# A change to a kernel

A Trainium2 kernel in raw Bass. Each change is traced through the code before it is run; then its result is given, and at the end why.

## The inputs

From the reference program:

~~~python
D_MODEL = 1024
BATCH = 1
SEQ = 256
DEPTH = 1
HG_HEADS = 4
HG_DK = 128
HG_DV = 128
HG_KEY_WIDTH = HG_HEADS * HG_DK
HG_WIDTH = HG_HEADS * HG_DV
HG_CHUNK = 64
MB_HEADS = 8
MB_DH = 64
MB_WIDTH = MB_HEADS * MB_DH
MB_BLOCK = 256
MB_TOPK = 3
MB_QCHUNK = 16
REL_BUCKETS = 32
REL_MAX_DIST = 128
N_GROUPS = 4
EXPERTS_PER_GROUP = 8
N_EXPERTS = N_GROUPS * EXPERTS_PER_GROUP
TOP_K = 2
EXPERT_HIDDEN = 512
MOE_BLOCK = 128
DN_ALPHA = (2.0 * DEPTH) ** 0.25
DN_BETA = (8.0 * DEPTH) ** -0.25
NORM_EPS = 1e-5
IN_SIZES = (HG_KEY_WIDTH, HG_KEY_WIDTH, HG_WIDTH, HG_WIDTH, MB_WIDTH, MB_WIDTH, MB_WIDTH, D_MODEL, D_MODEL)
IN_COLS = sum(IN_SIZES)
DEPTH_2 = 2
FOX_HEADS = 8
FOX_HEAD_DIM = 64
DIFF_HEADS = 4
DIFF_HEAD_DIM = 64
DIFF_V_DIM = 2 * DIFF_HEAD_DIM
FOX_WIDTH = FOX_HEADS * FOX_HEAD_DIM
DIFF_WIDTH = DIFF_HEADS * DIFF_V_DIM
MIX_WIDTH = FOX_WIDTH + DIFF_WIDTH
D_FF = 2816
Q_BLOCK = 128
ROPE_THETA = 10000.0
FFN_RES_WEIGHT = 0.5
IN_COLS_2 = int(sum(IN_SPLITS))
def setup_inputs(seed=0):
    out = dict(first_inputs(seed))
    for name, value in second_inputs(seed + 1).items():
        if name != "x":
            out[name + "_2"] = value
    return out
def setup_inputs(seed=0):
    import zlib
    import numpy as np
    out = dict(_drawn_inputs(seed))
    spreads = {}
    factors = {'lb_logits': 3.875,
     'hg_norm_g': 2.798,
     'rel_bias': 3.114,
     'b_group': 4.058,
     'b_expert': 4.35,
     'ffn1_norm_2': 4.287,
     'lambda_q1_2': 4.528,
     'diff_subln_2': 17.005,
     'ffn2_norm_2': 5.815,
     'final_norm_2': 7.493,
     'mix_norm_2': 2.973,
     'lambda_q2_2': 3.714,
     'lambda_k2_2': 3.305}
    for name, (base, spread) in spreads.items():
        noise = np.random.default_rng([zlib.crc32(name.encode()), seed]).standard_normal(out[name].shape)
        drawn = base * np.exp(spread * noise) if base else spread * noise
        out[name] = __import__('jax').numpy.asarray(drawn.astype(out[name].dtype))
    for name, factor in factors.items():
        out[name] = (out[name] * factor).astype(out[name].dtype)
    return out
~~~

## The kernel

This version passes the check below. Parts that the changes do not touch are left out, as marked.

~~~python
import math
from contextlib import ExitStack
import numpy as np
# ... lines 4 to 9 stand in the diff
AX = mybir.AxisListType
P = 128
T = 256
TT = T // P
D = 1024
KB = D // P
# ... lines 16 to 18 left out
MB_HEADS = 8
DH = 64
BUCKETS = 32
# ... lines 22 to 24 left out
EXPERTS = GROUPS * PER_GROUP
ROUTED = GROUPS + EXPERTS
TOP_K = 2
LAYERS = 2
D_FF = 2816
CHUNKS = D_FF // P
EPS = 1e-5
ALPHA = 2.0 ** 0.25
NEG = -1e30
# ... lines 34 to 39 stand in the diff
T_BLOCKS = 36
FIRST_SLOTS = 16 + 6
EXPERT_SLOTS = 4
MOE_SLOTS = EXPERTS * EXPERT_SLOTS
MIX_AT = CHUNKS
FFN2_AT = MIX_AT + V_SLOTS + 8
LAYER_SLOTS = FFN2_AT + CHUNKS
LAYER_AT = FIRST_SLOTS + MOE_SLOTS
# ... lines 48 to 61 stand in the diff
ROWS = {"b_router": ROUTED, "forget": LAYERS * 8}
def offsets(widths):
    at, out = 0, {}
    for name, width in widths.items():
        out[name] = (at, width)
# ... lines 67 to 76 left out
class Chain:
# ... lines 78 to 83 left out
    def mark(self, instruction):
        instruction.then_inc(self.sem, 1)
        self.n += 1
# ... lines 87 to 93 left out
def program(nc, x_in, first_w, moe_w, layer_w, consts_in, late_in, iota_in, params_in, rows_in, b_v_in, out):
    ctx = ExitStack()
# ... lines 96 to 101 stand in the diff
                sems[name] = ctx.enter_context(nc.semaphore(name))
            return sems[name]
        c_at, c_n = offsets(CONSTS)
        late_at, late_n = offsets(LATE)
        p_at, p_n = offsets(PARAMS)
        l_at, l_n = offsets(LAYER_PARAMS)
        r_at, r_n = offsets(ROWS)
        consts = sb("consts", [P, c_n])
# ... lines 110 to 116 stand in the diff
        stat = sb("stat", [P, 4, T])
        vtok = sb("vtok", [P, TT, D])
        probs = sb("probs", [P, 4, TT, T])
        probs_t = sb("probs_t", [P, 2, TT, T])
        small = sb("small", [P, 4, 4, TT])
        meta = sb("meta", [1, 3 * EXPERTS], I32)
        lbs = sb("lbs", [P, 24])
        negb = sb("negb", [P, 4])
        lams = sb("lams", [P, 8])
        ffs = sb("ffs", [P, 6, TT, 8])
# ... lines 127 to 134 stand in the diff
                v = area[:, at:at + n]
                if len(shape) > 1:
                    names = "abcd"[:len(shape)]
# ... lines 138 to 144 stand in the diff
        q_hg, f_hg, g_hg, k_hg = one["q"], one["f"], one["g"], one["k"]
        mq, mk, gates, grow, bias = one["mq"], one["mk"], one["gates"], one["grow"], one["bias"]
# ... lines 147 to 158 left out
        iota = before_ys[:, 3 * TT * ASSIGNED:3 * TT * ASSIGNED + ASSIGNED]
        ys_tok = area[:, 0:ASSIGNED // P * D].rearrange("p (i n) -> p i n", i=ASSIGNED // P)
# ... lines 161 to 167 stand in the diff
        ps = [ctx.enter_context(nc.psum_tensor(f"bank{i}", [P, 512], F32)) for i in range(8)]
        ring_full = [S(f"ring_full{i}") for i in range(RING)]
        def const(name, parts=P):
            at, n = c_at[name]
            return consts[0:parts, at:at + n]
        def late(name):
            at, n = late_at[name]
            return three["late"][:, at:at + n]
        def param(name, i, n=1, parts=P):
            at = p_at[name][0] + i
            return params[0:parts, at:at + n]
# ... lines 179 to 181 left out
        def gain(name, b):
            at = l_at[name][0] + b
            return cur[:, at:at + 1]
        def halves(bank):
# ... lines 186 to 191 stand in the diff
        def _(sp):
            def fill(n, src):
                sp.dma_start(ring[:, n % RING, :], src).then_inc(ring_full[n % RING], 16)
            def slot_of(w, at):
                return w[bass.ds(at, 1)].rearrange("a p n -> (a p) n")
            sp.dma_start(x_t[:], x_in).then_inc(S("x_loaded"), 16)
            for n in range(FIRST_SLOTS + 2 * EXPERT_SLOTS):
                if n >= RING and n < FIRST_SLOTS + RING - LAG:
                    sp.wait_ge(S("slot_used"), n - RING + LAG + 1)
                elif n >= RING:
                    sp.wait_ge(S("logits_done"), 1)
                fill(n, first_w[n] if n < FIRST_SLOTS else moe_w[n - FIRST_SLOTS])
            sp.wait_ge(S("meta_ready"), 1)
            with sp.Fori(0, EXPERTS // 2 - 1) as pair:
                for half in range(2):
                    before = sp.value_load(meta[0:1, bass.ds(2 * EXPERTS + 2 * pair + half + 1, 1)],
                                           min_val=1, max_val=EXPERTS + ASSIGNED // WIN)
                    for i in range(EXPERT_SLOTS):
                        if i == 0:
                            sp.wait_ge(S("down_done"), before)
                        fill(FIRST_SLOTS + EXPERT_SLOTS * half + i,
# ... lines 213 to 228 stand in the diff
        def _(pool):
            own = Chain(pool, S("pool_own"))
# ... lines 231 to 244 left out
            src = bass.AP(tensor=copies.tensor, offset=P - 1, ap=[[rows_of - 1, P], [2 * T, MB_HEADS], [1, LOCAL]])
            pool.dma_start(bias, src).then_inc(S("bias_loaded"), 16)
# ... lines 247 to 265 left out
            pool.dma_start(iota, iota_in).then_inc(S("iota_loaded"), 16)
            pool.memset(xs[:, :, ASSIGNED:], 0.0).then_inc(S("xs_zero"), 1)
            pool.wait_ge(S("x_updates"), 2)
            pool.dma_start(three["late"], late_in).then_inc(S("late_loaded"), 16)
            own.restart()
            with pool.Fori(0, LAYERS) as layer:
                attention("layer", 8 + 16 * layer, 8 + 12 * layer)
                own.restart()
        @block.tensor
        def _(pe):
# ... lines 276 to 285 stand in the diff
                    m.then_inc(S("slot_used"), 1)
                return m
            def half(bank, i, parts=P):
                return ps[bank][0:parts, i * T:(i + 1) * T]
            def column_sums(bank, src):
# ... lines 291 to 293 left out
            def attention(kind, s0, o0):
# ... lines 295 to 334 left out
                for s in range(len(scores) + 2):
                    if s < len(scores):
                        score(s)
                    for o, (end, _) in enumerate(outs):
                        if end == s - 1:
# ... lines 340 to 349 stand in the diff
                pe.wait_ge(S(name), 16)
            pe.matmul(half(5, 0, 8), param("rel", 0, 8, BUCKETS), const("bucket", BUCKETS),
# ... lines 352 to 372 left out
            for u, (what, b) in enumerate(projection_units()):
                if u >= 4:
                    pe.wait_ge(S("proj_read"), u - 3)
                if what == "t":
                    for side in range(2):
                        first = (b + side) * KB + (V_SLOTS * PER_SLOT if b >= 12 else 0)
# ... lines 379 to 381 left out
                else:
                    slot = arrived(4 + b)
                    for j in range(TT):
                        for k in range(KB):
                            m = pe.matmul(half(u % 4, j), x_t[:, k, j * P:(j + 1) * P],
                                          ring[:, slot, k * VCOLS:(k + 1) * VCOLS], start=k == 0, stop=False)
                            if j == 0 and k == 0:
                                m.then_inc(S("slot_used"), 1)
                        last = pe.matmul(half(u % 4, j), ones[0:1, :], b_v[:, b * VCOLS:(b + 1) * VCOLS],
                                         start=False, stop=True)
                last.then_inc(S("proj_done"), 1)
# ... lines 393 to 410 left out
            pe.wait_ge(S("o_copied"), MB_HEADS)
# ... lines 412 to 426 left out
            for j in range(TT):
                out_ap = ps[2][:, j * ROUTED:(j + 1) * ROUTED]
# ... lines 429 to 473 left out
            with pe.Fori(0, EXPERTS // 2) as pair:
                for odd in range(2):
                    start = pe.value_load(meta[0:1, bass.ds(2 * pair + odd, 1)], min_val=0, max_val=ASSIGNED)
                    passes = pe.value_load(meta[0:1, bass.ds(EXPERTS + 2 * pair + odd, 1)], min_val=1, max_val=T // WIN)
                    before = pe.value_load(meta[0:1, bass.ds(2 * EXPERTS + 2 * pair + odd, 1)], min_val=0,
                                           max_val=EXPERTS + ASSIGNED // WIN)
                    n0 = FIRST_SLOTS + EXPERT_SLOTS * odd
# ... lines 481 to 486 left out
                    with pe.Fori(0, passes) as w:
# ... lines 488 to 494 left out
                        pe.wait_ge(S("hid_ready"), before + w + 1)
# ... lines 496 to 499 left out
                        last.then_inc(S("down_done"), 1)
# ... lines 501 to 514 left out
            last.then_inc(S("wide_done"), 1)
            pe.wait_ge(S("x_updates"), 2)
            column_sums(0, x_t)
            pe.wait_ge(S("sq_ready"), 2)
            column_sums(1, sq)
# ... lines 520 to 546 stand in the diff
                    gate_up(1)
                    down(0, first=True)
                    with pe.Fori(0, 2) as g:
                        for i in range(RING):
                            gate_up(2 + i, g)
                            down(1 + i, g)
                    for c in range(18, CHUNKS):
# ... lines 554 to 582 stand in the diff
                            m.then_inc(S("forget_done"), 1)
                    else:
# ... lines 585 to 593 stand in the diff
                    .then_inc(S("lam_done"), 1)
# ... lines 595 to 600 left out
                for r in range(4):
                    pe.wait_ge(S("proj_read"), FIRST_UNITS + LAYER_UNITS * layer + V_SLOTS + 4 + r + 1)
# ... lines 603 to 612 left out
                for h in range(4):
# ... lines 614 to 624 stand in the diff
            with eng.Fori(0, 2) as g:
                for i in range(RING):
                    body(2 + i, RING * g)
            for c in range(18, CHUNKS):
                body(c, 0)
        @block.scalar
        def _(act):
            own = Chain(act, S("act_own"))
            def root(name, value, out_ap, in_ap, told):
                act.wait_ge(S(name), value)
                act.activation(out_ap, in_ap, ACT.Sqrt).then_inc(S(told), 1)
            def squares(waited, value):
                act.wait_ge(S(waited), value)
                act.activation(sq[:], x_t[:], ACT.Square).then_inc(S("sq_ready"), 1)
            def attention(kind, s0, o0):
                scores, outs = attention_units(kind)
                for s in range(len(scores) + 2):
# ... lines 642 to 648 left out
                    for o, (end, _) in enumerate(outs):
                        if end == s - 2:
# ... lines 651 to 653 left out
                            act.copy(probs_t[:, o % 2, :, :], halves(2 + o % 2)).then_inc(S("turned_copied"), 1)
# ... lines 655 to 658 left out
            for u, (what, b0) in enumerate(projection_units()):
                act.wait_ge(S("proj_done"), u + 1)
                if what == "v":
                    m = act.copy(vtok[:, :, b0 * VCOLS:(b0 + 1) * VCOLS], halves(u % 4))
                for side in range(2 if what == "t" else 0):
                    b = b0 + side
                    src, by = ps[u % 4][:, side * T:(side + 1) * T], param("b_in", b)
# ... lines 666 to 700 left out
            for k in range(KB):
                act.wait_ge(S("gathered"), k + 1)
                act.copy(xs[:, k, 0:ASSIGNED], ps[4 + k % 4][:, :]).then_inc(S("xs_ready"), 1)
            act.wait_ge(S("meta_ready"), 1)
            with act.Fori(0, EXPERTS) as e:
                passes = act.value_load(meta[0:1, bass.ds(EXPERTS + e, 1)], min_val=1, max_val=T // WIN)
                before = act.value_load(meta[0:1, bass.ds(2 * EXPERTS + e, 1)], min_val=0,
                                        max_val=EXPERTS + ASSIGNED // WIN)
                with act.Fori(0, passes) as w:
                    act.wait_ge(S("up_done"), before + w + 1)
                    act.activation(two["sg"], ps[0][:, :], ACT.Silu).then_inc(S("moe_silu"), 1)
            for n in range(2 * (ASSIGNED // P)):
                act.wait_ge(S("ys_tok_done"), n + 1)
                i, k = n // 2, n % 2
                act.copy(ys_tok[:, i, k * 512:(k + 1) * 512], ps[2 * (i % 2) + k][:, :])\
# ... lines 716 to 736 stand in the diff
                        m = act.copy(vtok[:, :, u * VCOLS:(u + 1) * VCOLS], halves(u % 4))
                    else:
                        b = 2 * (u - V_SLOTS)
                        m = act.activation(qk[:, b:b + 2, :], halves(u % 4), ACT.Copy,
                                           scale=DH ** -0.5 if b % 8 < 4 else 1.0)
                    m.then_inc(S("proj_read"), 1)
                    if u == 1:
                        act.wait_ge(S("forget_shifted"), layer + 1)
# ... lines 745 to 760 stand in the diff
            tt, ts, stt = dve.tensor_tensor, dve.tensor_scalar, dve.scalar_tensor_tensor
            def over(a, n, where=1):
                v = a.unsqueeze(where)
                return v.to_broadcast([*v.shape[:where], n, *v.shape[where + 1:]])
# ... lines 765 to 809 left out
            def residual(value, x_by, by, told=True):
                dve.wait_ge(S("wide_done"), value)
                for b in range(4):
# ... lines 813 to 815 left out
                    else:
                        m = stt(xb, pb, by, xb, ALU.mult, ALU.add)
                m.then_inc(S("x_updates"), 1)
            def rms_stat(value, bank=0):
                dve.wait_ge(S("sum_ready"), 4 + value)
# ... lines 821 to 831 stand in the diff
                own(ts(stat[:, 0, :], ps[0][:, 0:T], 1.0 / D, None, ALU.mult))
                tt(x_t[:], x_t[:], over(stat[:, 0, :], KB), ALU.subtract).then_inc(S("centred"), 1)
                dve.wait_ge(S("sum_ready"), 2 * n)
                ts(stat[:, 1, :], ps[1][:, 0:T], 1.0 / D, EPS, ALU.mult, ALU.add).then_inc(S("var_ready"), 1)
# ... lines 836 to 845 left out
            tt(lbs[:, 8:12], l1, lbs[:, 0:4], ALU.subtract).then_inc(S("lb_shifted"), 1)
# ... lines 847 to 852 left out
            ts(lbs[:, 20:24], param("b_in", 12, 4), DH ** -0.5, None, ALU.mult).then_inc(S("lb_ready"), 1)
# ... lines 854 to 914 left out
            flat = stat[:, :, :].rearrange("p a t -> p (a t)").rearrange("p (h j t) -> p h j t", h=4, j=TT)
# ... lines 916 to 931 left out
            for j in range(KB):
# ... lines 933 to 935 left out
                tt(sq[:, j, :], sq[:, j, :], stat[:, j % 2, :], ALU.add).then_inc(S("mixed_ready"), 1)
# ... lines 937 to 945 left out
            top1, top2, den, w1, w2 = (routing[:, a:a + TT] for a in (616, 618, 620, 622, 624))
# ... lines 947 to 957 left out
            tt(shifted, lg, over(gmax, GROUPS, 2), ALU.subtract).then_inc(S("group_shifted"), 1)
# ... lines 959 to 968 left out
            tt(second, top2, top1, ALU.subtract).then_inc(S("second_shifted"), 1)
# ... lines 970 to 983 left out
            ts(passes, cnt, WIN + 0.5, 1.0, ALU.is_gt, ALU.add).then_inc(S("counts_ready"), 1)
            dve.wait_ge(S("starts_done"), 1)
            dve.tensor_copy(meta[:], ps[2][0:1, 128:128 + 3 * EXPERTS]).then_inc(S("meta_ready"), 1)
# ... lines 987 to 1009 left out
            with dve.Fori(0, EXPERTS) as e:
                start = dve.value_load(meta[0:1, bass.ds(e, 1)], min_val=0, max_val=ASSIGNED)
                passes_r = dve.value_load(meta[0:1, bass.ds(EXPERTS + e, 1)], min_val=1, max_val=T // WIN)
                before = dve.value_load(meta[0:1, bass.ds(2 * EXPERTS + e, 1)], min_val=0,
                                        max_val=EXPERTS + ASSIGNED // WIN)
                with dve.Fori(0, passes_r) as w:
                    at = nc.s_assert_within(start + WIN * w, 0, ASSIGNED,
                                            skip_runtime_bounds_check_because="it begins at an assigned token")
                    dve.wait_ge(S("moe_silu"), before + w + 1)
# ... lines 1019 to 1021 left out
                    dve.wait_ge(S("down_done"), before + w + 1)
                    for half in range(2):
                        m = dve.tensor_copy(ys[:, 4 * half:4 * half + 4, bass.ds(at, WIN)],
                                            ps[2 + half][:, :].rearrange("p (k n) -> p k n", k=4))
                    m.then_inc(S("ys_written"), 1)
            dve.memset(lams[:, 7:8], 0.0).then_inc(S("moe_done"), 1)
            residual(2, ALPHA, 1.0)
            layer_norm(2, "ln2_g", "ln2_b", "x_updates")
# ... lines 1030 to 1040 stand in the diff
                own.mark(dve.tensor_copy(cur[:, 0:l_n], params[:, bass.ds(p_at["layers"][0] + l_n * layer, l_n)]))
                own(dve.tensor_copy(cur[:, l_n:l_n + 2], consts[:, bass.ds(c_at["lam_init"][0] + 2 * layer, 2)]))
                at = l_at["lam"][0]
                for i in range(2):
# ... lines 1045 to 1060 stand in the diff
                own(stt(lams[:, 4:5], lams[:, 3:4], cur[:, l_n:l_n + 1], lams[:, 2:3], ALU.subtract, ALU.subtract))
                for r in range(4):
                    dve.wait_ge(S("rotated"), 4 * layer + r + 1)
                    pair = qk[:, 8 + 2 * r:10 + 2 * r, :]
                    turned = rotated[:, r % 2, :, :]
                    own.mark(tt(turned, halves(6 + r % 2), over(late("sin"), 2), ALU.mult))
# ... lines 1067 to 1072 stand in the diff
                m.then_inc(S("od_var_ready"), 1)
                dve.wait_ge(S("od_std_ready"), layer + 1)
# ... lines 1075 to 1087 stand in the diff
    bucket = np.arange(T, dtype=np.int64)
    half = BUCKETS // 2
    d = np.maximum(bucket, 1).astype(np.float32)
    log_part = half + (np.log(d / np.float32(half)) / np.float32(math.log(MAX_DIST / half))
# ... lines 1092 to 1102 left out
    tables = {
# ... lines 1104 to 1111 left out
    inv = (1.0 / (np.float32(10000.0) ** (np.arange(0, DH, 2, dtype=np.float32) / np.float32(DH)))).astype(np.float32)
    angle = np.concatenate([t.astype(np.float32)[:, None] * inv[None, :]] * 2, axis=1)
    causal = np.stack([np.where(t[None, :] <= (idx + j * P)[:, None], 0.0, NEG) for j in range(TT)], 1)
    late = {"cos": np.tile(np.cos(angle).T, (2, 1)), "sin": np.tile(np.sin(angle).T, (2, 1)),
# ... lines 1116 to 1122 stand in the diff
def flat(*parts):
    return np.concatenate([p.reshape(P, -1) for p in parts], axis=1)
def slots(a, n):
# ... lines 1126 to 1139 stand in the diff
    first = 0
    for name, n in (("q", 512), ("f", 512), ("v", 512), ("g", 512), ("mq", 512), ("mk", 512), ("mv", 512),
                    ("ga", 1024), ("gb", 1024)):
        at[name] = slice(first, first + n)
        first += n
    early, later = ("q", "f", "g"), ("mq", "mk", "ga", "gb")
# ... lines 1146 to 1155 left out
    layer_w = np.empty((LAYERS * LAYER_SLOTS, P, SLOT), np.float32)
    for n in range(LAYERS):
        at_n = n * LAYER_SLOTS
        for first, name in ((0, "ffn1"), (FFN2_AT, "ffn2")):
            gu, down = i[f"{name}_w_gate_up_2"][n], i[f"{name}_w_down_2"][n]
            gate, up = sub_blocks(gu[:, :D_FF]), sub_blocks(gu[:, D_FF:])
# ... lines 1162 to 1171 stand in the diff
    rel = np.zeros((P, MB_HEADS), np.float32)
    rel[:BUCKETS] = i["rel_bias"]
    per_layer = []
    for n in range(LAYERS):
        lam = np.zeros((P, 4), np.float32)
        for c, name in enumerate(("lambda_q1_2", "lambda_k1_2", "lambda_q2_2", "lambda_k2_2")):
            lam[:DH, c] = i[name][n]
        per_layer += [columns(i["ffn1_norm_2"][n]), columns(i["mix_norm_2"][n]), columns(i["ffn2_norm_2"][n]),
                      columns(i["diff_subln_2"][n]), lam]
    params = np.concatenate([
        b_in, columns(i["lb_logits"][0]), columns(i["lb_logits"][1]), columns(i["hg_norm_g"][0]),
        columns(i["ln1_g"][0]), columns(i["ln1_b"][0]), columns(i["ln2_g"][0]), columns(i["ln2_b"][0]),
        rel, columns(i["final_norm_2"]), *per_layer], axis=1)
    rows = np.concatenate([i["b_group"][0], i["b_expert"][0], i["forget_bias_2"].reshape(-1)])[None]
# ... lines 1186 to 1191 stand in the diff
    import concourse.bacc as bacc
    from concourse.bass_utils import run_bass_kernel_spmd
# ... lines 1194 to 1202 left out
~~~

## The check

Each version is built for the chip and then run in the instruction-level simulator with its race detector on. The run must end, and the outputs must be finite and agree with the reference within bounds. A version can fail by a data race, a semaphore race, a deadlock, NaN or inf, wrong values, a read of memory that it has not written, or a refusal by the build. The simulator fills memory that was never written with NaN and refuses most reads of bytes that still belong to an earlier tile.

## Change 1, to the kernel above

~~~diff
--- before.py
+++ after.py
@@ -4,6 +4,7 @@
 import concourse.bass as bass
 from concourse import mybir
 F32 = mybir.dt.float32
+F32R = mybir.dt.float32r
 I32 = mybir.dt.int32
 ALU = mybir.AluOpType
 ACT = mybir.ActivationFunctionType
@@ -34,6 +35,8 @@
 PER_SLOT = 24
 SLOT = PER_SLOT * P
 RING = 8
+RAW = (6, 7, 0, 1)
+PART_A = 16
 LAG = 2
 VCOLS = 256
 V_SLOTS = 4
@@ -48,14 +51,13 @@
 WIN = 128
 ASSIGNED = T * TOP_K
 ROUTER_AT = 8 * P
-FORGET_AT = KB * VCOLS
 FIRST_UNITS = 22
 LAYER_UNITS = 12
 LOCAL = T + P
 CONSTS = {"ident": P, "ones": P, "tri": P, "tri_strict": P, "rot": P, "band": SUB * SUB,
           "blk": P // SUB, "rev_group": GROUPS, "rev_expert": EXPERTS, "bucket": T,
           "lam_init": 2 * LAYERS}
-LATE = {"cos": T, "sin": T, "causal": TT * T}
+LATE = {"cos": T, "sin": T, "causal": TT * T, "forget": LAYERS * KB * 8}
 PARAMS = {"b_in": T_BLOCKS, "lb": 8, "hg_g": 4, "ln1_g": 8, "ln1_b": 8, "ln2_g": 8, "ln2_b": 8,
           "rel": 8, "final": 8, "layers": LAYERS * 29}
 LAYER_PARAMS = {"ffn1": 8, "mix": 8, "ffn2": 8, "subln": 1, "lam": 4}
@@ -96,6 +98,14 @@
     with ctx:
         def sb(name, shape, dt=F32):
             return ctx.enter_context(nc.sbuf_tensor(name, shape, dt))
+        def overlaid(name, shape, before, parts, after):
+            with nc.sbuf_tensor(name, shape, F32) as first:
+                pass
+            sb(f"{name}_before", [P, before])
+            later = [sb(part, [P, *s], F32R) for part, s in parts.items()]
+            if after:
+                sb(f"{name}_after", [P, after])
+            return first, *later
         sems = {}
         def S(name):
             if name not in sems:
@@ -110,7 +120,8 @@
         params = sb("params", [P, p_n])
         cur = sb("cur", [P, l_n + 2])
         rows = sb("rows", [1, r_n])
-        ring = sb("ring", [P, RING, SLOT])
+        ring, w_hi, w_lo = overlaid("ring", [P, RING, SLOT], 2 * SLOT,
+                                    {"w_hi": (2, SLOT), "w_lo": (2, SLOT)}, 2 * SLOT)
         x_t = sb("x_t", [P, KB, T])
         h_t = sb("h_t", [P, KB, T])
         sq = sb("sq", [P, KB, T])
@@ -127,8 +138,11 @@
         band = sb("band", [P, 8, SUB])
         decays = sb("decays", [P, 2, 4 * NSUB])
         AREA = 14336
-        area = sb("area", [P, AREA])
-        def carve(sizes):
+        SPLIT = 2 * (KB + 2) * T
+        area, h_hi, h_lo, hid_hi, hid_lo = overlaid(
+            "area", [P, AREA], AREA - SPLIT,
+            {"h_hi": (KB, T), "h_lo": (KB, T), "hid_hi": (2, T), "hid_lo": (2, T)}, 0)
+        def carve(sizes, limit=AREA):
             at, got = 0, {}
             for name, shape in sizes.items():
                 n = math.prod(shape)
@@ -138,7 +152,7 @@
                     v = v.rearrange(f"p ({' '.join(names)}) -> p {' '.join(names)}", **dict(zip(names, shape)))
                 got[name] = v
                 at += n
-            assert at <= AREA, at
+            assert at <= limit, at
             return got
         one = carve({"q": (4, T), "f": (4, T), "g": (4, T), "k": (4, T), "mq": (4, T), "mk": (4, T),
                      "gates": (16, T), "grow": (4, T), "bias": (MB_HEADS, LOCAL)})
@@ -161,7 +175,7 @@
         routing = probs[:, 0:2, :, :].rearrange("p r a t -> p (r a t)")
         counts_t = probs[0:EXPERTS, 2, :, :].rearrange("p a t -> p (a t)")
         three = carve({"qk": (16, T), "rot": (2, 2, T), "od": (4, T), "ncum": (T,), "sg": (2, T),
-                       "hid": (4, T), "late": (late_n,)})
+                       "hid": (2, T), "late": (late_n,)}, AREA - SPLIT)
         qk, od, ncum, rotated = three["qk"], three["od"], three["ncum"], three["rot"]
         scratch = nc.dram_tensor("bias_rows_dram", [8, 2 * T], F32, kind="Internal").ap()
         copies = nc.dram_tensor("bias_copies_dram", [P, MB_HEADS * 2 * T], F32, kind="Internal").ap()
@@ -186,6 +200,7 @@
             return ps[bank][:, :].rearrange("p (a t) -> p a t", a=2)
         def settled(eng):
             eng.sem_inc(S("waits_passed"), 1)
+        layer_full = [S(f"layer_full{i}") for i in range(len(RAW))]
         ones, ident = const("ones"), const("ident")
         block = ctx.enter_context(nc.Block())
         @block.sync
@@ -213,16 +228,16 @@
                              slot_of(moe_w, 2 * EXPERT_SLOTS * (pair + 1) + EXPERT_SLOTS * half + i))
             before = sp.value_load(meta[0:1, 3 * EXPERTS - 1:3 * EXPERTS], min_val=1,
                                    max_val=EXPERTS + ASSIGNED // WIN)
-            last = sp.value_load(meta[0:1, 2 * EXPERTS - 1:2 * EXPERTS], min_val=1, max_val=T // WIN)
-            sp.wait_ge(S("down_done"), before + last)
+            sp.wait_ge(S("down_done"), before)
             settled(sp)
-            with sp.Fori(0, LAYERS) as layer:
-                with sp.Fori(0, LAYER_SLOTS // RING) as g:
-                    for i in range(RING):
-                        sp.wait_ge(S("slot_used"),
-                                   FIRST_SLOTS - RING + LAG + 1 + i + LAYER_SLOTS * layer + RING * g)
-                        fill(LAYER_AT + i, slot_of(layer_w, LAYER_SLOTS * layer + RING * g + i))
-            sp.wait_ge(S("h_ready"), 3 * LAYERS + 1)
+            for i, place in enumerate(RAW):
+                sp.dma_start(ring[:, place, :], layer_w[i]).then_inc(layer_full[i], 16)
+            with sp.Fori(0, LAYERS * LAYER_SLOTS // len(RAW) - 1) as g:
+                for i, place in enumerate(RAW):
+                    sp.wait_ge(S("lo_ready"), 2 * len(RAW) * g + 2 * i + 2)
+                    sp.dma_start(ring[:, place, :], slot_of(layer_w, len(RAW) * (g + 1) + i))\
+                        .then_inc(layer_full[i], 16)
+            sp.wait_ge(S("h_made"), KB * (3 * LAYERS + 1))
             sp.dma_start(out, h_t[:]).then_inc(S("stored"), 16)
             sp.wait_ge(S("stored"), 16)
         @block.gpsimd
@@ -276,10 +291,10 @@
             def arrived(n, more=0):
                 pe.wait_ge(ring_full[n % RING], 16 * (n // RING + 1) + 16 * more)
                 return n % RING
-            def sub_product(out_ap, n0, i, moving, more=0, **flags):
+            def sub_product(out_ap, n0, i, moving, **flags):
                 n = n0 + i // PER_SLOT
                 if i % PER_SLOT == 0:
-                    arrived(n, more)
+                    arrived(n)
                 at = i % PER_SLOT * P
                 m = pe.matmul(out_ap, ring[:, n % RING, at:at + P], moving, **flags)
                 if i % PER_SLOT == 0:
@@ -340,10 +355,10 @@
                             turn(o)
                         if end == s - 2:
                             values(o)
-            def out_product(n0, first, src, more=0):
+            def out_product(n0, first, src):
                 for j in range(KB):
                     for k in range(KB):
-                        last = sub_product(half(4 + j // 2, j % 2), n0, first + j * KB + k, src[:, k, :], more,
+                        last = sub_product(half(4 + j // 2, j % 2), n0, first + j * KB + k, src[:, k, :],
                                            start=k == 0, stop=k == KB - 1)
                 last.then_inc(S("wide_done"), 1)
             for name in ("consts_loaded", "params_loaded", "rows_loaded", "b_v_loaded", "x_loaded"):
@@ -520,27 +535,46 @@
             def norm_sum(value):
                 pe.wait_ge(S("sq_ready"), 2 + value)
                 column_sums(0, sq)
+            def product(out_ap, a_hi, a_lo, b_hi, b_lo, start, stop, **flags):
+                first = pe.matmul(out_ap, a_hi, b_hi, start=start, stop=False, **flags)
+                pe.matmul(out_ap, a_hi, b_lo, start=False, stop=False, **flags)
+                return first, pe.matmul(out_ap, a_lo, b_hi, start=False, stop=stop, **flags)
+            def weight_product(out_ap, q, at, b_hi, b_lo, start, stop, **flags):
+                return product(out_ap, w_hi[:, q % 2, at:at + P], w_lo[:, q % 2, at:at + P], b_hi, b_lo,
+                               start, stop, **flags)
             with pe.Fori(0, LAYERS) as layer:
-                turns = LAYER_SLOTS // RING * layer
-                def swiglu(at, f):
+                def part_ready(q, part, g=0):
+                    pe.wait_ge(S("lo_ready"), 2 * LAYER_SLOTS * layer + 2 * q + (1 if part == "A" else 2) + 16 * g)
+                def streamed(out_ap, q0, i, k, last):
+                    q = q0 + i // PER_SLOT
+                    if i % PER_SLOT in (0, PART_A):
+                        part_ready(q, "A" if i % PER_SLOT == 0 else "B")
+                    m0, m = weight_product(out_ap, q, i % PER_SLOT * P, h_hi[:, k, :], h_lo[:, k, :],
+                                           start=k == 0, stop=k == KB - 1)
+                    if i % PER_SLOT == 0:
+                        m0.then_inc(S("a_begun"), 1)
+                    if last:
+                        m.then_inc(S(last), 1)
+                def swiglu(at, f, norm):
                     def gate_up(c, g=0):
-                        slot = arrived(LAYER_AT + at + c, turns + g)
+                        part_ready(at + c, "A", g)
                         pe.wait_ge(S("hid_made"), 2 * CHUNKS * layer + f * CHUNKS + c + 1 + 8 * g)
                         for side in range(2):
                             for k in range(KB):
-                                w = (side * KB + k) * P
-                                m = pe.matmul(half(c % 4, side), ring[:, slot, w:w + P], h_t[:, k, :],
-                                              start=k == 0, stop=k == KB - 1)
+                                if c == 0 and side == 0:
+                                    norm_block(norm, k)
+                                m0, m = weight_product(half(c % 4, side), at + c, (side * KB + k) * P, h_hi[:, k, :],
+                                                       h_lo[:, k, :], start=k == 0, stop=k == KB - 1)
                                 if side == 0 and k == 0:
-                                    m.then_inc(S("slot_used"), 1)
+                                    m0.then_inc(S("a_begun"), 1)
                         m.then_inc(S("gate_up_done"), 1)
                     def down(c, g=0, first=False, last=False):
-                        slot = (LAYER_AT + at + c) % RING
+                        part_ready(at + c, "B", g)
                         pe.wait_ge(S("hid_made"), 2 * CHUNKS * layer + f * CHUNKS + c + 5 + 8 * g)
                         for j in range(KB):
-                            w = (2 * KB + j) * P
-                            m = pe.matmul(half(4 + j // 2, j % 2), ring[:, slot, w:w + P], three["hid"][:, c % 4, :],
-                                          start=first and j % 2 == 0, stop=last, skip_group_check=True)
+                            _, m = weight_product(half(4 + j // 2, j % 2), at + c, (2 * KB + j) * P,
+                                                  hid_hi[:, c % 2, :], hid_lo[:, c % 2, :],
+                                                  start=first and j % 2 == 0, stop=last, skip_group_check=True)
                         if last:
                             m.then_inc(S("wide_done"), 1)
                     gate_up(0)
@@ -554,29 +588,34 @@
                         gate_up(c)
                         down(c - 1)
                     down(CHUNKS - 1, last=True)
+                def norm_block(norm, k):
+                    pe.wait_ge(S("h_ready"), KB * 3 * layer + KB * (norm - 1) + k + 1)
                 norm_sum(3 * layer + 1)
-                pe.wait_ge(S("h_ready"), 3 * layer + 1)
-                swiglu(0, 0)
+                swiglu(0, 0, 1)
                 norm_sum(3 * layer + 2)
-                pe.wait_ge(S("h_ready"), 3 * layer + 2)
                 for u in range(LAYER_UNITS):
                     if u >= 4:
                         pe.wait_ge(S("proj_read"), FIRST_UNITS + LAYER_UNITS * layer + u - 3)
                     if u < V_SLOTS:
-                        slot = arrived(LAYER_AT + MIX_AT + u, turns)
+                        part_ready(MIX_AT + u, "A")
+                        side = (MIX_AT + u) % 2
                         for j in range(TT):
+                            tokens = slice(j * P, (j + 1) * P)
                             for k in range(KB):
-                                m = pe.matmul(half(u % 4, j), h_t[:, k, j * P:(j + 1) * P],
-                                              ring[:, slot, k * VCOLS:(k + 1) * VCOLS], start=k == 0, stop=k == KB - 1)
+                                if u == 0 and j == 0:
+                                    norm_block(2, k)
+                                cols = slice(k * VCOLS, (k + 1) * VCOLS)
+                                m0, m = product(half(u % 4, j), h_hi[:, k, tokens], h_lo[:, k, tokens],
+                                                w_hi[:, side, cols], w_lo[:, side, cols], start=k == 0, stop=k == KB - 1)
                                 if j == 0 and k == 0:
-                                    m.then_inc(S("slot_used"), 1)
+                                    m0.then_inc(S("a_begun"), 1)
                         m.then_inc(S("proj_done"), 1)
                         if u == 0:
                             for j in range(TT):
                                 for k in range(KB):
-                                    at = FORGET_AT + k * 8
+                                    at = late_at["forget"][0] + k * 8
                                     pe.matmul(ps[4][:, j * 8:j * 8 + 8], h_t[:, k, j * P:(j + 1) * P],
-                                              ring[:, slot, at:at + 8], start=k == 0, stop=False)
+                                              three["late"][:, bass.ds(at + KB * 8 * layer, 8)], start=k == 0, stop=False)
                                 m = pe.matmul(ps[4][:, j * 8:j * 8 + 8], ones[0:1, :],
                                               rows[0:1, bass.ds(r_at["forget"][0] + 8 * layer, 8)],
                                               start=False, stop=True)
@@ -585,9 +624,8 @@
                         for side in range(2):
                             b = 2 * (u - V_SLOTS) + side
                             for k in range(KB):
-                                last = sub_product(half(u % 4, side), LAYER_AT + MIX_AT + V_SLOTS, b * KB + k,
-                                                   h_t[:, k, :], turns, start=k == 0, stop=k == KB - 1)
-                        last.then_inc(S("proj_done"), 1)
+                                streamed(half(u % 4, side), MIX_AT + V_SLOTS, b * KB + k, k,
+                                         "proj_done" if side == 1 and k == KB - 1 else None)
                 pe.wait_ge(S("lam_ready"), layer + 1)
                 pe.wait_ge(S("forget_shifted"), layer + 1)
                 pe.matmul(ps[4][:, 256:258], ones[0:DH, :], lams[0:DH, 0:2], start=True, stop=True)\
@@ -614,11 +652,16 @@
                     m = pe.matmul(half(6 + h // 2, h % 2), ones, sq[:, h, :], start=True, stop=True)
                 m.then_inc(S("od_sum_ready"), 1)
                 pe.wait_ge(S("mix_in_ready"), layer + 1)
-                out_product(LAYER_AT + MIX_AT + V_SLOTS, 16 * KB, h_t, turns)
+                for j in range(KB):
+                    for k in range(KB):
+                        streamed(half(4 + j // 2, j % 2), MIX_AT + V_SLOTS, (16 + j) * KB + k, k,
+                                 "wide_done" if j == k == KB - 1 else None)
                 norm_sum(3 * layer + 3)
-                pe.wait_ge(S("h_ready"), 3 * layer + 3)
-                swiglu(FFN2_AT, 1)
+                swiglu(FFN2_AT, 1, 3)
             norm_sum(3 * LAYERS + 1)
+        MIX_STEPS = {u: [MIX_AT + u + 1] for u in range(V_SLOTS)}
+        for s in range(1, 6):
+            MIX_STEPS.setdefault(V_SLOTS + s * PER_SLOT // 16 - 1, []).append(MIX_AT + V_SLOTS + s)
         def over_chunks(eng, body):
             body(0, 0)
             body(1, 0)
@@ -716,21 +759,44 @@
                     .then_inc(S("ys_tok_copied"), 1)
             squares("centred", 2)
             root("var_ready", 2, stat[:, 2, :], stat[:, 1, :], "std_ready")
-            def norm(value):
+            def norm(value, split=True):
                 squares("x_updates", 2 + value)
                 root("var_ready", 2 + value, stat[:, 2, :], stat[:, 1, :], "std_ready")
+                for b in range(KB if split else 0):
+                    act.wait_ge(S("h_made"), KB * (value - 1) + b + 1)
+                    settled(act)
+                    act.copy(h_hi[:, b, :], h_t[:, b, :]).then_inc(S("h_hi_ready"), 1)
+            def hi_part(layer, q, part, more=0, counts=1):
+                lo, hi = (0, PART_A * P) if part == "A" else (PART_A * P, SLOT)
+                if part == "A":
+                    act.wait_ge(layer_full[q % 4], 16 * (LAYER_SLOTS // 4) * layer + 16 * (q // 4 + 1) + 4 * more)
+                settled(act)
+                act.copy(w_hi[:, q % 2, lo:hi], ring[:, RAW[q % 4], lo:hi]).then_inc(S("hi_ready"), counts)
+            def split_step(layer, q, more=0):
+                act.wait_ge(S("a_begun"), LAYER_SLOTS * layer + q + 1 + more)
+                token_major = MIX_AT <= q < MIX_AT + V_SLOTS
+                if not token_major:
+                    hi_part(layer, q, "B", more)
+                if q < LAYER_SLOTS - 1:
+                    hi_part(layer, q + 1, "A", more, 2 if token_major else 1)
             def swiglu(layer, f):
+                at = FFN2_AT * f
                 def gate(c, more):
                     n = 2 * CHUNKS * layer + CHUNKS * f + c + more
                     act.wait_ge(S("gate_up_done"), n + 1)
                     act.wait_ge(S("hid_made"), n + 3)
                     act.activation(three["sg"][:, c % 2, :], ps[c % 4][:, 0:T], ACT.Silu).then_inc(S("silu_done"), 1)
+                    if c < CHUNKS - 1:
+                        split_step(layer, at + c + 1, more)
+                split_step(layer, at)
                 over_chunks(act, gate)
             own.restart()
             with act.Fori(0, LAYERS) as layer:
+                hi_part(layer, 0, "A")
                 norm(3 * layer + 1)
                 swiglu(layer, 0)
                 norm(3 * layer + 2)
+                split_step(layer, MIX_AT)
                 for u in range(LAYER_UNITS):
                     act.wait_ge(S("proj_done"), FIRST_UNITS + LAYER_UNITS * layer + u + 1)
                     if u < V_SLOTS:
@@ -745,16 +811,24 @@
                         own(act.activation(ffs[:, 2, :, :], ffs[:, 1, :, :], ACT.Exp))
                         act.activation(ffs[:, 4, :, :], ffs[:, 2, :, :], ACT.Ln, bias=1.0)\
                             .then_inc(S("forget_log"), 1)
+                    for q in MIX_STEPS.get(u, ()):
+                        split_step(layer, q)
                 act.wait_ge(S("lam_done"), layer + 1)
                 act.activation(lams[:, 2:4], ps[4][:, 256:258], ACT.Exp).then_inc(S("lam_exp"), 1)
                 attention("layer", 8 + 16 * layer, 8 + 12 * layer)
                 act.wait_ge(S("o_copied"), 8 + 12 * layer + 12)
                 act.activation(sq[:, 0:4, :], od[:], ACT.Square).then_inc(S("od_sq_ready"), 1)
+                act.copy(h_hi[:, 0:4, :], h_t[:, 0:4, :]).then_inc(S("fox_hi_ready"), 1)
                 root("od_var_ready", layer + 1, sq[:, 4:8, :], sq[:, 4:8, :], "od_std_ready")
+                act.wait_ge(S("diff_made"), layer + 1)
+                settled(act)
+                act.copy(h_hi[:, 4:8, :], h_t[:, 4:8, :]).then_inc(S("diff_hi_ready"), 1)
+                split_step(layer, MIX_AT + V_SLOTS + 6)
+                split_step(layer, MIX_AT + V_SLOTS + 7)
                 norm(3 * layer + 3)
                 swiglu(layer, 1)
                 own.restart()
-            norm(3 * LAYERS + 1)
+            norm(3 * LAYERS + 1, split=False)
         @block.vector
         def _(dve):
             own = Chain(dve, S("dve_own"))
@@ -821,11 +895,29 @@
                 ts(stat[:, 1, :], ps[bank][:, 0:T], 1.0 / D, EPS, ALU.mult, ALU.add).then_inc(S("var_ready"), 1)
                 dve.wait_ge(S("std_ready"), 2 + value)
                 own(dve.reciprocal(stat[:, 3, :], stat[:, 2, :]))
-            def norm(value, gain_of):
+            def norm(value, gain_of, split=True):
                 rms_stat(value)
-                for b in range(KB):
-                    m = stt(h_t[:, b, :], x_t[:, b, :], gain_of(b), stat[:, 3, :], ALU.mult, ALU.mult)
-                m.then_inc(S("h_ready"), 1)
+                for b in range(KB + 1):
+                    if b < KB:
+                        stt(h_t[:, b, :], x_t[:, b, :], gain_of(b), stat[:, 3, :], ALU.mult, ALU.mult)\
+                            .then_inc(S("h_made"), 1)
+                    if split and b:
+                        dve.wait_ge(S("h_hi_ready"), KB * (value - 1) + b)
+                        settled(dve)
+                        tt(h_lo[:, b - 1, :], h_t[:, b - 1, :], h_hi[:, b - 1, :].bitcast(F32), ALU.subtract)\
+                            .then_inc(S("h_ready"), 1)
+            def lo_part(layer, q, part, more=0, counts=1):
+                lo, hi = (0, PART_A * P) if part == "A" else (PART_A * P, SLOT)
+                dve.wait_ge(S("hi_ready"), 2 * LAYER_SLOTS * layer + 2 * q + (1 if part == "A" else 2) + 2 * more)
+                settled(dve)
+                tt(w_lo[:, q % 2, lo:hi], ring[:, RAW[q % 4], lo:hi], w_hi[:, q % 2, lo:hi].bitcast(F32),
+                   ALU.subtract).then_inc(S("lo_ready"), counts)
+            def split_step(layer, q, more=0):
+                token_major = MIX_AT <= q < MIX_AT + V_SLOTS
+                if not token_major:
+                    lo_part(layer, q, "B", more)
+                if q < LAYER_SLOTS - 1:
+                    lo_part(layer, q + 1, "A", more, 2 if token_major else 1)
             def layer_norm(n, g, b, told):
                 dve.wait_ge(S("x_updates"), n)
                 dve.wait_ge(S("sum_ready"), 2 * n - 1)
@@ -1030,11 +1122,24 @@
             dve.sem_inc(S("hid_made"), 4)
             dve.wait_ge(S("late_loaded"), 16)
             def swiglu(layer, f):
+                at = FFN2_AT * f
                 def hidden(c, more):
                     n = 2 * CHUNKS * layer + CHUNKS * f + c + more
+                    hid = three["hid"][:, c % 2, :]
                     dve.wait_ge(S("silu_done"), n + 1)
-                    tt(three["hid"][:, c % 4, :], three["sg"][:, c % 2, :], ps[c % 4][:, T:2 * T], ALU.mult)\
+                    dve.wait_ge(S("hid_made"), n + 3)
+                    settled(dve)
+                    tt(hid, three["sg"][:, c % 2, :], ps[c % 4][:, T:2 * T], ALU.mult).then_inc(S("hid_whole"), 1)
+                    dve.wait_ge(S("hid_whole"), n + 1)
+                    settled(dve)
+                    dve.tensor_copy(hid_hi[:, c % 2, :], hid).then_inc(S("hid_hi_made"), 1)
+                    dve.wait_ge(S("hid_hi_made"), n + 1)
+                    settled(dve)
+                    tt(hid_lo[:, c % 2, :], hid, hid_hi[:, c % 2, :].bitcast(F32), ALU.subtract)\
                         .then_inc(S("hid_made"), 1)
+                    if c < CHUNKS - 1:
+                        split_step(layer, at + c + 1, more)
+                split_step(layer, at)
                 over_chunks(dve, hidden)
             own.restart()
             with dve.Fori(0, LAYERS) as layer:
@@ -1045,16 +1150,21 @@
                     m = tt(lams[0:DH, i:i + 1], cur[0:DH, at + 2 * i:at + 2 * i + 1],
                            cur[0:DH, at + 2 * i + 1:at + 2 * i + 2], ALU.mult)
                 m.then_inc(S("lam_ready"), 1)
+                lo_part(layer, 0, "A")
                 norm(3 * layer + 1, lambda b: gain("ffn1", b))
                 swiglu(layer, 0)
                 residual(3 + 3 * layer, 1.0, 0.5)
                 norm(3 * layer + 2, lambda b: gain("mix", b))
+                split_step(layer, MIX_AT)
                 dve.wait_ge(S("forget_done"), layer + 1)
                 z = ffs[:, 0, :, :]
                 own(dve.tensor_copy(z, ps[4][:, 0:TT * 8].rearrange("p (j n) -> p j n", j=TT)))
                 stt(ffs[:, 1, :, :], z, -1.0, z, ALU.mult, ALU.min).then_inc(S("forget_shifted"), 1)
+                split_step(layer, MIX_AT + 1)
                 dve.wait_ge(S("forget_log"), layer + 1)
                 stt(ffs[:, 5, :, :], z, 0.0, ffs[:, 4, :, :], ALU.min, ALU.subtract).then_inc(S("log_f_ready"), 1)
+                for q in range(MIX_AT + 2, MIX_AT + V_SLOTS + 6):
+                    split_step(layer, q)
                 dve.wait_ge(S("cum_done"), layer + 1)
                 ts(ncum[0:8, :], ps[5][0:8, 0:T], -1.0, None, ALU.mult).then_inc(S("ncum_ready"), 1)
                 dve.wait_ge(S("lam_exp"), layer + 1)
@@ -1067,6 +1177,9 @@
                     own(tt(pair, pair, over(late("cos"), 2), ALU.mult))
                     tt(pair, pair, turned, ALU.add).then_inc(S("rope_done"), 1)
                 attention("layer", 8 + 16 * layer, 8 + 12 * layer)
+                dve.wait_ge(S("fox_hi_ready"), layer + 1)
+                settled(dve)
+                own.mark(tt(h_lo[:, 0:4, :], h_t[:, 0:4, :], h_hi[:, 0:4, :].bitcast(F32), ALU.subtract))
                 dve.wait_ge(S("od_sum_ready"), layer + 1)
                 for i in range(2):
                     m = ts(sq[:, 4 + 2 * i:6 + 2 * i, :], halves(6 + i), 1.0 / P, EPS, ALU.mult, ALU.add)
@@ -1075,13 +1188,19 @@
                 own(dve.reciprocal(sq[:, 4:8, :], sq[:, 4:8, :]))
                 own(tt(od, od, sq[:, 4:8, :], ALU.mult))
                 ts(h_t[:, 4:8, :], od, gain("subln", 0), cur[:, l_n + 1:l_n + 2], ALU.mult, ALU.mult)\
+                    .then_inc(S("diff_made"), 1)
+                dve.wait_ge(S("diff_hi_ready"), layer + 1)
+                settled(dve)
+                tt(h_lo[:, 4:8, :], h_t[:, 4:8, :], h_hi[:, 4:8, :].bitcast(F32), ALU.subtract)\
                     .then_inc(S("mix_in_ready"), 1)
+                split_step(layer, MIX_AT + V_SLOTS + 6)
+                split_step(layer, MIX_AT + V_SLOTS + 7)
                 residual(4 + 3 * layer, 1.0, 1.0)
                 norm(3 * layer + 3, lambda b: gain("ffn2", b))
                 swiglu(layer, 1)
                 residual(5 + 3 * layer, 1.0, 0.5)
                 own.restart()
-            norm(3 * LAYERS + 1, lambda b: param("final", b))
+            norm(3 * LAYERS + 1, lambda b: param("final", b), split=False)
 def constant_tables():
     idx = np.arange(P)
     t = np.arange(T)
@@ -1116,7 +1235,7 @@
             "causal": causal.reshape(P, -1)}
     iota = np.tile(np.arange(ASSIGNED), (P, 1))
     pack = lambda names, of: np.concatenate([np.asarray(of[n], np.float32) for n in names], axis=1)
-    return pack(CONSTS, tables), pack(LATE, late), iota.astype(np.float32)
+    return pack(CONSTS, tables), pack(("cos", "sin", "causal"), late), iota.astype(np.float32)
 def sub_blocks(w):
     k, n = w.shape
     return w.reshape(k // P, P, n // P, P).transpose(1, 2, 0, 3)
@@ -1126,14 +1245,15 @@
     full = np.zeros((P, n * SLOT), np.float32)
     full[:, :a.shape[1]] = a
     return full.reshape(P, n, SLOT).transpose(1, 0, 2)
-def token_major(w, more=()):
+def token_major(w):
     out = []
     for v in range(w.shape[1] // VCOLS):
         part = w[:, v * VCOLS:(v + 1) * VCOLS].reshape(KB, P, VCOLS).transpose(1, 0, 2)
-        out.append(slots(flat(part, *(more if v == 0 else ())), 1))
+        out.append(slots(flat(part), 1))
     return np.concatenate(out)
 def columns(v):
     return v.reshape(-1, P).T
+FORGET = slice(3 * MB_HEADS * DH, 3 * MB_HEADS * DH + 8)
 def layouts(i):
     w, b = i["w_in"][0], i["b_in"][0]
     at = {}
@@ -1162,10 +1282,9 @@
             for c in range(CHUNKS):
                 layer_w[at_n + first + c] = flat(gate[:, c], up[:, c], down[c * P:(c + 1) * P])
         w2 = i["w_in_2"][n]
-        fq, fk, fv, ff, dq, dk, dv = np.split(w2, np.cumsum([512, 512, 512, 8, 512, 512]), axis=1)
-        forget = ff.reshape(KB, P, 8).transpose(1, 0, 2)
+        fq, fk, fv, _, dq, dk, dv = np.split(w2, np.cumsum([512, 512, 512, 8, 512, 512]), axis=1)
         m = at_n + MIX_AT
-        layer_w[m:m + V_SLOTS] = token_major(np.concatenate([fv, dv], axis=1), (forget,))
+        layer_w[m:m + V_SLOTS] = token_major(np.concatenate([fv, dv], axis=1))
         layer_w[m + V_SLOTS:m + V_SLOTS + 8] = slots(
             flat(*[sub_blocks(v) for v in (fq, fk, dq, dk, i["w_out_2"][n])]), 8)
     b_in = np.concatenate([columns(b[at[n]]) for n in early + later], axis=1)
@@ -1186,6 +1305,8 @@
     b_v = np.concatenate([b[at["v"]], b[at["mv"]]])[None]
     x = i["x"][0].T.reshape(KB, P, T).transpose(1, 0, 2)
     consts, late, iota = constant_tables()
+    late = np.concatenate([late] + [i["w_in_2"][n][:, FORGET].reshape(KB, P, 8).transpose(1, 0, 2).reshape(P, -1)
+                                    for n in range(LAYERS)], axis=1)
     return {"x": x, "first_w": first_w, "moe_w": moe_w, "layer_w": layer_w, "consts": consts, "late": late,
             "iota": iota, "params": params, "rows": rows, "b_v": b_v}
 def kernel(**inputs):
~~~

### Trace

1. The diff, in order.
- Names: `F32R`, `RAW = (6,7,0,1)`, `PART_A = 16`. `FORGET_AT` goes and LATE gains "forget".
- `overlaid` lays w_hi/w_lo over ring places 2..5 and h_hi/h_lo/hid_hi/hid_lo over the tail of area. `hid` shrinks to 2.
- SP: last MoE wait shortened; layer weights go to four raw places on `layer_full`, paced by `lo_ready`; the store waits `h_made`.
- PE: three F32R products per product; waits on `lo_ready`, `h_ready` per block; increments `a_begun`.
- ACT writes hi parts (`hi_ready`, `h_hi_ready`), DVE writes lo parts (`lo_ready`, `h_ready`). `MIX_STEPS` places the splits.
- Host: forget columns move from the weight slot to `late`.

2. Space. SLOT = 3072. Ring is 2+2+2+2 places, so w_hi is places 2,3 and w_lo 4,5. SPLIT = 2·10·256 = 5120; the parts are 2048+2048+512+512 = 5120. `three`: 4096+1024+1024+256+512+512+1152 = 8576, limit 14336−5120 = 9216. It fits and does not touch the F32R tail.

3. Is `sp.wait_ge(S("down_done"), before)` too early? `before` is meta[95], the passes before expert 31. Expert 30 uses slots 22..25, places 6,7,0,1; expert 31 uses 26..29, places 2..5. RAW is exactly expert 30's places, and PE matmuls complete in program order. Places 2..5 are first overwritten by `hi_part(layer, 0, "A")`, which stands behind ACT's `ys_tok_done` waits, produced after the experts' loop.

4. Load counts. FFN2_AT = 22+4+8 = 34, LAYER_SLOTS = 56, total 112. Four loads plus 27·4 = 112. Reloading place i at trip g waits `lo_ready` at 8g+2i+2, slot 4g+i fully split. Trip 0: 2 for slot 0; trip 26, i = 3: 216 for slot 107. ACT waits 224·layer+16(q//4+1)+4·more; more = 8 gives 32, two loads of that place. Only one DMA per semaphore is in flight, because a reload needs the previous contents consumed.

5. Two counts per slot when B is skipped. After slot 22's A the count is 45. `split_step(22)` writes A of 23 with counts 2: 47 = 2·23+1. Slot 25's A gives 51, A of 26 gives 53 = 2·26+1. B of 26 gives 54. Slot 55 ends at 112 and layer 1 begins at 113. SP's waits 46..52 are met by the next A. Slot 26's own load needs 46, which slot 23's A gives, so no cycle.

6. Is an engine increment of 2 legal? The Trainium skill's overview says compute semaphores step by 1 while DMA ones step by 16. Here `.then_inc(S("hi_ready"), counts)` has counts 2 for four splits per layer. `dve.sem_inc(S("hid_made"), 4)` is a sequencer operation, so it proves nothing. The constructor takes a count argument; whether it refuses 2 is not shown. A residual risk stays.

7. Overwrites of w_hi/w_lo in the SwiGLU. PE order: gate_up(c−1), down(c−2), gate_up(c), down(c−1). `split_step(q)` waits `a_begun` q+1, so the first matmul of slot q is complete. It writes B of side q%2, last read by down(q−2), and A of the other side, last read by gate_up(q−1). Both finished. DVE follows through `hi_ready`. Trips c = 0, 1, 2..9, 10..17 (g = 1, +16 in `lo_ready`), 18..21 keep parity.

8. Progress there. gate_up(0) needs A; ACT then makes B(0), A(1); gate_up(1) begins; gate(0) then split(1) gives B(1), A(2); down(0) has B(0) and hid. gate_up(2) has A(2). c = 21 skips its split, since `at + 21` was split at c = 20.

9. Mix steps. Unit 0..3 keys give slots 23..26. For s = 1..5 the keys are 4,6,7,9,10; the slots begin in units 5,7,8,10,11, one later each time. PE needs before those points: B26 at i=16 and A27 at i=24 (made after unit 3); B27 i=40, A28 i=48 (after unit 4); B28 i=64, A29 i=72 (after unit 6); B29 i=88, A30 i=96 (after unit 7); B30, A31 in unit 11 (after unit 9). All are made in time. B31 and A32 come after unit 10 and serve the output product; 32 and 33 follow `diff_hi_ready`. DVE interleaves forget: ACT at unit 1 needs `forget_shifted`, given before DVE's split(23); DVE needs `forget_log`, given before ACT's split(24). No cycle.

10. Norm handshake. DVE makes h_t[b] (`h_made`), ACT copies (`h_hi_ready`), DVE subtracts b−1 after issuing b. `h_ready` is 8 per norm, 24 per layer, matching `KB * 3 * layer + KB * (norm - 1) + k + 1`. Final `h_made` is 8·7 = 56. PE's first matmul into bank 0 stands after block 0's wait, so the statistics read of bank 0 is finished. Old h_hi readers are closed by `wide_done` in `residual`.

11. hid buffers. Does two suffice? hidden(c) overwrites hid_hi[c%2], read by down(c−2). `silu_done` n+1 implies gate_up(c) is complete, and that stands behind down(c−2). DVE's own reads of hid are closed by `hid_made` n+3, with 4 added at the start.

12. New PE read of `late`: DVE waits `late_loaded` before any layer `lo_ready` increment, and PE waits those. Host width 768+128... the table pieces 256+256+512 and 2·64 give 1152, equal to late_n. FORGET 1536..1544 is the old fourth split piece; `at + 64 * layer` picks its layer.

13. Output product operands. fox: `o_copied` then `fox_hi_ready`; DVE's lo is `own.mark`ed before later `own(...)` steps and before `mix_in_ready`. diff: `diff_made`, then `diff_hi_ready`, then lo. `Chain`'s call body is left out.

14. Operands. Both matmul inputs are F32R tensors written by F32R-output instructions; the subtraction reads hi as F32. Only lo·lo is dropped. In `down`, the even j's first matmul clears a bank's bits and odd j finds them clear, before anything is accumulated there.

15. Weighing: no fault follows from the printed lines. Riskiest new access is the rewrite of `w_hi[:, q % 2]` while PE streams, closed by `act.wait_ge(S("a_begun"), ...)`. The remaining doubt is the increment of 2 and the builder's handling of overlaid F32R tensors. The forecast is a pass.

Verdict before the run: it passes the check (chance of passing: 76 in 100).

### Result

The version passed the check.

## Why change 1 passed

A near version was refused by the build:

~~~text
AssertionError: ran out of SBUF while allocating tensor area (dt.float32[128, 14336]); need 57344B, have 56736B (base=172608, top=229344)
  line 1319, in kernel: program(nc, *args, out)
  line 142, in program: area, h_hi, h_lo, hid_hi, hid_lo = overlaid(
  line 102, in overlaid: with nc.sbuf_tensor(name, shape, F32) as first:
~~~

From that version to this one (the hunks that bear on the fault; one other is left out):

~~~diff
--- before.py
+++ after.py
@@ -58,8 +58,8 @@
           "blk": P // SUB, "rev_group": GROUPS, "rev_expert": EXPERTS, "bucket": T,
           "lam_init": 2 * LAYERS}
-LATE = {"cos": T, "sin": T, "causal": TT * T}
+LATE = {"cos": T, "sin": T, "causal": TT * T, "forget": LAYERS * KB * 8}
 PARAMS = {"b_in": T_BLOCKS, "lb": 8, "hg_g": 4, "ln1_g": 8, "ln1_b": 8, "ln2_g": 8, "ln2_b": 8,
-          "rel": 8, "final": 8, "layers": LAYERS * 93}
-LAYER_PARAMS = {"ffn1": 8, "mix": 8, "ffn2": 8, "subln": 1, "lam": 4, "forget": KB * 8}
+          "rel": 8, "final": 8, "layers": LAYERS * 29}
+LAYER_PARAMS = {"ffn1": 8, "mix": 8, "ffn2": 8, "subln": 1, "lam": 4}
 ROWS = {"b_router": ROUTED, "forget": LAYERS * 8}
 def offsets(widths):
@@ -614,7 +614,7 @@
                             for j in range(TT):
                                 for k in range(KB):
-                                    at = l_at["forget"][0] + k * 8
+                                    at = late_at["forget"][0] + k * 8
                                     pe.matmul(ps[4][:, j * 8:j * 8 + 8], h_t[:, k, j * P:(j + 1) * P],
-                                              cur[:, at:at + 8], start=k == 0, stop=False)
+                                              three["late"][:, bass.ds(at + KB * 8 * layer, 8)], start=k == 0, stop=False)
                                 m = pe.matmul(ps[4][:, j * 8:j * 8 + 8], ones[0:1, :],
                                               rows[0:1, bass.ds(r_at["forget"][0] + 8 * layer, 8)],
@@ -1297,6 +1297,5 @@
             lam[:DH, c] = i[name][n]
         per_layer += [columns(i["ffn1_norm_2"][n]), columns(i["mix_norm_2"][n]), columns(i["ffn2_norm_2"][n]),
-                      columns(i["diff_subln_2"][n]), lam,
-                      i["w_in_2"][n][:, FORGET].reshape(KB, P, 8).transpose(1, 0, 2).reshape(P, -1)]
+                      columns(i["diff_subln_2"][n]), lam]
     params = np.concatenate([
         b_in, columns(i["lb_logits"][0]), columns(i["lb_logits"][1]), columns(i["hg_norm_g"][0]),
@@ -1307,4 +1306,6 @@
     x = i["x"][0].T.reshape(KB, P, T).transpose(1, 0, 2)
     consts, late, iota = constant_tables()
+    late = np.concatenate([late] + [i["w_in_2"][n][:, FORGET].reshape(KB, P, 8).transpose(1, 0, 2).reshape(P, -1)
+                                    for n in range(LAYERS)], axis=1)
     return {"x": x, "first_w": first_w, "moe_w": moe_w, "layer_w": layer_w, "consts": consts, "late": late,
             "iota": iota, "params": params, "rows": rows, "b_v": b_v}
~~~

The tightest place is total SBUF. The forget columns of both layers now ride in `three["late"]`, a view inside `area`, so they add no allocation. `three` is 8576 floats against the limit `AREA - SPLIT` = 9216, and `AREA` itself stays 14336.

The near version kept them in resident tensors. `"layers": LAYERS * 93` instead of `LAYERS * 29` widens `params` by 128 floats, 512 B. `"forget": KB * 8` in `LAYER_PARAMS` widens `cur` by 64 floats, 256 B. That is 768 B before `area` is placed.

The message gives base=172608 and top=229344, so 56736 B were free for 57344 B: 608 B short. Taking back 768 B leaves 57504 B, a margin of 160 B if no padding intervenes. That base is computed, not printed by a run.

The rule comes from the message: a tensor must fit between base and top. `overlaid` adds nothing, since it frees the first tensor and allocates the same bytes again in parts.

The new reader is ordered: DVE passes `dve.wait_ge(S("late_loaded"), 16)` before any layer increment of `lo_ready`, for which PE waits. The simulator pass settles nothing about the chip; a chip run is not run.

The trace in hindsight. The forecast was right. Steps 7 to 9, with the `a_begun` and `lo_ready` counts, decided it, and their numbers recount correctly.

Step 12 is false in "Host width 768+128": the tables are 256+256+512 = 1024, and 1024+128 = 1152, the sum the same step then gives.

Step 2 added up only the places of `ring` and the views inside `area`; no step weighed the whole SBUF, where the near version broke.

The result settles two doubts for the builder and simulator: `then_inc` with a count of 2, and F32R tensors laid over freed F32 ones. Step 13 left the body of `Chain` open as not printed.

To carry over. When a change moves small constants into tensors that live for the whole kernel, add the bytes of every widened tensor, a per-layer copy such as `cur` included, and compare with placing them in a view of an area already allocated.
